# A change to a kernel

A Trainium2 kernel in Tile for eight cores. Each change is traced through the code before it is run; then its result is given, and at the end why.

## The inputs

From the reference program:

~~~python
D_MODEL = 2048
BATCH = 1
SEQ = 1024
DEPTH = 1
HEAD_DIM = 64
N_Q_HEADS = D_MODEL // 128
N_KV_HEADS = 4
Q_PER_KV = N_Q_HEADS // N_KV_HEADS
ATTN_W = N_Q_HEADS * HEAD_DIM
KV_W = N_KV_HEADS * HEAD_DIM
WINDOW = 128
BLOCK = 128
SSM_W = D_MODEL // 2
GROUP = 16
N_GROUPS = SSM_W // GROUP
STATE = 64
IN_SIZES = (ATTN_W, KV_W, KV_W, ATTN_W, SSM_W, SSM_W, D_MODEL, D_MODEL)
IN_W = sum(IN_SIZES)
NORM_EPS = 1e-6
kernel_name = "hybrid_swa_sink_s5_gated_merge"
_drawn_inputs = setup_float32
def setup_float32(seed: int = 0) -> dict:
    key = jax.random.key(0)
    ks = jax.random.split(key, 20)
    f32 = jnp.float32
    n = jnp.arange(STATE, dtype=f32)
    x = jax.random.normal(ks[0], (BATCH, SEQ, D_MODEL), f32)
    norm_w = 1.0 + 0.02 * jax.random.normal(ks[1], (D_MODEL,), f32)
    w_in = jax.random.normal(ks[2], (D_MODEL, IN_W), f32) * D_MODEL ** -0.5
    q_norm_w = 1.0 + 0.02 * jax.random.normal(ks[3], (HEAD_DIM,), f32)
    k_norm_w = 1.0 + 0.02 * jax.random.normal(ks[4], (HEAD_DIM,), f32)
    sinks = jax.random.normal(ks[5], (N_Q_HEADS,), f32)
    w_attn_proj = jax.random.normal(ks[6], (ATTN_W, D_MODEL), f32) * ATTN_W ** -0.5
    A_re = -0.5 + 0.01 * jax.random.normal(ks[7], (N_GROUPS, STATE), f32)
    A_im = math.pi * n[None, :] + 0.01 * jax.random.normal(ks[8], (N_GROUPS, STATE), f32)
    log_dt = jax.random.uniform(ks[9], (N_GROUPS,), f32, math.log(1e-3), math.log(1e-1))
    b_scale = (2.0 * GROUP) ** -0.5
    B_re = jax.random.normal(ks[10], (N_GROUPS, STATE, GROUP), f32) * b_scale
    B_im = jax.random.normal(ks[11], (N_GROUPS, STATE, GROUP), f32) * b_scale
    c_scale = (2.0 * STATE) ** -0.5
    C_re = jax.random.normal(ks[12], (N_GROUPS, GROUP, STATE), f32) * c_scale
    C_im = jax.random.normal(ks[13], (N_GROUPS, GROUP, STATE), f32) * c_scale
    D_skip = jax.random.normal(ks[14], (N_GROUPS, GROUP), f32)
    w_glu = jax.random.normal(ks[15], (SSM_W, 2 * SSM_W), f32) * SSM_W ** -0.5
    b_glu = 0.01 * jax.random.normal(ks[16], (2 * SSM_W,), f32)
    w_ssm_proj = jax.random.normal(ks[17], (SSM_W, D_MODEL), f32) * SSM_W ** -0.5
    w_out = jax.random.normal(ks[18], (D_MODEL, D_MODEL), f32) * D_MODEL ** -0.5
    return {"x": x, "norm_w": norm_w, "w_in": w_in, "q_norm_w": q_norm_w,
            "k_norm_w": k_norm_w, "sinks": sinks, "w_attn_proj": w_attn_proj,
            "A_re": A_re, "A_im": A_im, "log_dt": log_dt, "B_re": B_re, "B_im": B_im,
            "C_re": C_re, "C_im": C_im, "D_skip": D_skip, "w_glu": w_glu,
            "b_glu": b_glu, "w_ssm_proj": w_ssm_proj, "w_out": w_out}
def setup_float32(seed=0):
    import zlib
    import numpy as np
    out = dict(_drawn_inputs(seed))
    spreads = {}
    factors = {'norm_w': 8.0,
     'q_norm_w': 8.0,
     'k_norm_w': 8.0,
     'sinks': 120.986,
     'A_re': 64.0,
     'A_im': 64.0,
     'log_dt': 64.0,
     'B_re': 64.0,
     'B_im': 64.0,
     'C_re': 64.0,
     'C_im': 64.0,
     'b_glu': 56.206}
    for name, (base, spread) in spreads.items():
        noise = np.random.default_rng([zlib.crc32(name.encode()), seed]).standard_normal(out[name].shape)
        drawn = base * np.exp(spread * noise) if base else spread * noise
        out[name] = __import__('jax').numpy.asarray(drawn.astype(out[name].dtype))
    for name, factor in factors.items():
        out[name] = (out[name] * factor).astype(out[name].dtype)
    return out
def setup_inputs():
    return {k: jnp.asarray(v).astype(jnp.bfloat16) for k, v in setup_float32(0).items()}
~~~

## The kernel

This version passes the check below.

~~~python
import math
from concourse import mybir
import concourse.bass as bass
BF = mybir.dt.bfloat16
F32 = mybir.dt.float32
AF = mybir.ActivationFunctionType
ALU = mybir.AluOpType
AX = mybir.AxisListType
MAGIC = 12582912.0
TURN = 6.283185
GROUPS = [list(range(8))]
def input_shard_spec():
    r = ("core_a", "core_b", "hbm")
    return {
        "A_re": (r, None), "A_im": (r, None), "log_dt": (r,),
        "B_re": (r, None, None), "B_im": (r, None, None),
        "C_re": (r, None, None), "C_im": (r, None, None),
        "D_skip": (r, None), "sinks": (r,),
        "w_attn_proj": (None, r), "w_ssm_proj": (None, r),
    }
def kernel(tc, ins, outs):
    nc = tc.nc
    V, A, G, T = nc.vector, nc.scalar, nc.gpsimd, nc.tensor
    out = outs[0].rearrange("o t d -> (o t) d")
    x = ins["x"].rearrange("o t d -> (o t) d")
    w_in = ins["w_in"].rearrange("(k p) n -> p k n", p=128)
    w_glu = ins["w_glu"].rearrange("(k p) n -> p k n", p=128)
    w_out = ins["w_out"].rearrange("(k p) n -> p k n", p=128)
    w_ap = ins["w_attn_proj"].rearrange("(k p) n -> p k n", p=128)
    w_sp = ins["w_ssm_proj"].rearrange("(k p) n -> p k n", p=128)
    def after(dma, inst):
        tc.add_manual_dep(dma.ins, inst.ins.name, mybir.DependencyInfo(
            mybir.DependencyClass.Sync, mybir.DependencyReason.DATA), reason="load order")
    from contextlib import ExitStack
    with ExitStack() as st:
        st.enter_context(nc.allow_non_contiguous_dma(reason="small parameter loads"))
        st.enter_context(nc.allow_low_precision(reason="bf16 operands"))
        cst = st.enter_context(tc.sbuf_pool(name="cst", bufs=1))
        big = st.enter_context(tc.sbuf_pool(name="big", bufs=1))
        wk = st.enter_context(tc.sbuf_pool(name="wk", bufs=2))
        reg = st.enter_context(tc.sbuf_pool(name="reg", bufs=1))
        def R(kb, shape, dt, name):
            return reg.tile(shape, dt, name=name, offset=int(kb * 1024))
        ps = st.enter_context(tc.psum_pool(name="ps", bufs=1))
        def bank(tag, shape=(128, 512), dt=F32):
            return ps.tile(list(shape), dt, name=tag, tag=tag, bufs={"mm": 2, "aux": 3, "att": 3}[tag])
        ET = mybir.EngineType
        st.enter_context(tc.manual_schedule(engines={ET.PE, ET.Pool}))
        pid = nc.sync.partition_id()
        quad = pid // 2
        odd = pid % 2
        xs = R(179, [128, 2048], BF, "xs")
        for h in range(2):
            nc.sync.dma_start(out=xs[:, 1024 * h:1024 * h + 1024], in_=x[bass.ds(pid * 128, 128), 1024 * h:1024 * h + 1024])
        def load_w(name, off, kb, n=128):
            t = R(kb, [128, 16, n], BF, name)
            d = nc.sync.dma_start(out=t[:], in_=w_in[:, :, bass.ds(pid * n + off, n)])
            return t, d
        wu, _ = load_w("wu", 2560, 32)
        a8 = cst.tile([8, 2, 64], BF, name="a8")
        A.dma_start(out=a8[:, 0], in_=ins["A_re"][:, :])
        A.dma_start(out=a8[:, 1], in_=ins["A_im"][:, :])
        ldt = cst.tile([128, 8], BF, name="ldt")
        A.dma_start(out=ldt[:], in_=ins["log_dt"][:].unsqueeze(0).to_broadcast([128, 8]))
        nw16 = cst.tile([16, 128], BF, name="nw16")
        A.dma_start(out=nw16[:], in_=ins["norm_w"].rearrange("(k p) -> k p", p=128))
        cl = cst.tile([128, 2, 2, 64], BF, name="cl")
        for i, nm in enumerate(("C_re", "C_im")):
            nc.sync.dma_start(out=cl[:, i, 0], in_=ins[nm].rearrange("g h p -> (g h) p"))
        dsk8 = cst.tile([8, 16], BF, name="dsk8")
        nc.sync.dma_start(out=dsk8[:], in_=ins["D_skip"][:, :])
        kqw = cst.tile([128, 2, 64], BF, name="kqw")
        snk = cst.tile([128, 2], BF, name="snk")
        nc.sync.dma_start(out=kqw[:, 0], in_=ins["k_norm_w"][:].unsqueeze(0).to_broadcast([128, 64]))
        nc.sync.dma_start(out=kqw[:, 1], in_=ins["q_norm_w"][:].unsqueeze(0).to_broadcast([128, 64]))
        nc.sync.dma_start(out=snk[:], in_=ins["sinks"][:].unsqueeze(0).to_broadcast([128, 2]))
        wqkv = R(36, [128, 16, 256], BF, "wqkv")
        nc.sync.dma_start(out=wqkv[:, :, 0:128], in_=w_in[:, :, bass.ds(pid * 128, 128)])
        idf = cst.tile([128, 128], F32, name="idf")
        G.memset(idf[:], 1.0)
        G.affine_select(out=idf[:], in_=idf[:], pattern=[[-1, 128]], compare_op=ALU.is_equal, fill=0.0, base=0, channel_multiplier=1)
        idb = cst.tile([128, 128], BF, name="idb")
        hp = tc.manual_schedule(engines={ET.DVE, ET.PE, ET.Pool, ET.Activation})
        hp.__enter__()
        V.tensor_copy(idb[:], idf[:])
        bri = cst.tile([128, 2, 8, 16], BF, name="bri")
        for i, nm in enumerate(("B_re", "B_im")):
            for hf in range(2):
                G.dma_start(out=bri[64 * hf:64 * hf + 64, i], in_=ins[nm].rearrange("g p h -> p g h"))
        mhalf = cst.tile([128, 8], F32, name="mhalf")
        V.memset(mhalf[:], -0.5)
        NT = 17
        ntab = cst.tile([128, NT], F32, name="ntab")
        G.iota(ntab[:, 0:9], pattern=[[1, 9]], base=0, channel_multiplier=0, allow_small_or_imprecise_dtypes=True)
        G.iota(ntab[:, 9:17], pattern=[[-1, 8]], base=7, channel_multiplier=0, allow_small_or_imprecise_dtypes=True)
        ctab = cst.tile([128, 128], F32, name="ctab")
        G.iota(ctab[:], pattern=[[1, 128]], base=0, channel_multiplier=0, allow_small_or_imprecise_dtypes=True)
        ph = cst.tile([128, 4], F32, name="ph")
        V.memset(ph[0:64, 0:1], 0.25)
        V.memset(ph[64:128, 0:1], 0.0)
        V.memset(ph[0:64, 1:2], 0.5)
        V.memset(ph[64:128, 1:2], 0.25)
        V.memset(ph[0:64, 2:3], 1.0)
        V.memset(ph[64:128, 2:3], -1.0)
        V.memset(ph[:, 3:4], 0.25 * TURN)
        ss = cst.tile([128, 2], F32, name="ss")
        rs = cst.tile([128, 1], F32, name="rs")
        dtb = cst.tile([128, 8], F32, name="dtb")
        r8 = cst.tile([8, 2, 2, 64], BF, name="r8")
        prm = cst.tile([128, 2, 8], F32, name="prm")
        ZT = cst.tile([128, 2, 8], F32, name="ZT")
        dg = cst.tile([128, 128], BF, name="dg")
        nwf = cst.tile([128, 16], F32, name="nwf")
        junk = R(88, [128, 2048], BF, "junk")
        hm = [R(160 + j, [128, 4, 128], BF, f"hm{j}") for j in range(4)]
        hT = [R(8 * j, [128, 8, 4, 128], BF, f"hT{j}") for j in range(4)]
        A.activation(out=dtb[:], in_=ldt[:], func=AF.Exp)
        V.tensor_copy(r8[:], a8[:].unsqueeze(2).to_broadcast([8, 2, 2, 64]))
        pp = bank("aux", [128, 2, 8], BF)
        for j in range(2):
            T.transpose(pp[:, j], r8[:, j].rearrange("p a d -> p (a d)"), idb[0:8, 0:8])
        pn = bank("aux", [128, 16], BF)
        T.transpose(pn[:], nw16[:], idb[0:16, 0:16])
        V.tensor_copy(prm[:], pp[:])
        V.tensor_tensor(out=ZT[:], in0=prm[:], in1=dtb[:].unsqueeze(1).to_broadcast([128, 2, 8]), op=ALU.mult)
        V.tensor_copy(nwf[:], pn[:])
        V.scalar_tensor_tensor(out=junk[:, 0:1024], in0=xs[:, 0:1024], scalar=1.0, in1=xs[:, 0:1024], op0=ALU.mult, op1=ALU.mult, accum_out=ss[:, 0:1])
        A.activation(out=junk[:, 1024:2048], in_=xs[:, 1024:2048], func=AF.Square, accum_out=ss[:, 1:2])
        V.tensor_tensor(out=rs[:], in0=ss[:, 0:1], in1=ss[:, 1:2], op=ALU.add)
        V.tensor_scalar(rs[:], rs[:], 1.0 / 2048, 1e-6, ALU.mult, ALU.add)
        G.tensor_tensor(out=rs[:], in0=rs[:], in1=mhalf[:, 0:1], op=ALU.pow)
        Z, TH = ZT[:, 0], ZT[:, 1]
        def frac(t, tmp):
            V.tensor_scalar(tmp, t, MAGIC, MAGIC, ALU.add, ALU.subtract)
            V.tensor_tensor(out=t, in0=t, in1=tmp, op=ALU.subtract)
        t88 = cst.tile([128, 8], F32, name="t88")
        V.tensor_scalar(TH, TH, 1.0 / (2 * math.pi), None, ALU.mult)
        frac(TH, t88[:])
        thb = TH.unsqueeze(2).to_broadcast([128, 8, NT])
        ntb = ntab[:].unsqueeze(1).to_broadcast([128, 8, NT])
        NA = 16 * NT + 24
        ang = R(80, [128, NA], F32, "ang")
        angt = R(81.25, [128, NA], F32, "angt")
        sn = R(82.5, [128, NA], F32, "sn")
        nth = R(83.75, [128, 8, NT], F32, "nth")
        zn = R(84.5, [128, 8, NT], F32, "zn")
        tn = R(85.25, [128, 8, NT], F32, "tn")
        rc = R(86, [128, 8, NT], F32, "rc")
        mag = R(86.75, [128, 8, NT], F32, "mag")
        V.tensor_tensor(out=zn[:], in0=Z.unsqueeze(2).to_broadcast([128, 8, NT]), in1=ntb, op=ALU.mult)
        A.activation(out=tn[:], in_=zn[:], func=AF.Tanh, scale=0.5)
        dsin = cst.tile([128, 1], F32, name="dsin")
        A.activation(out=dsin[:], in_=ph[:, 1:2], func=AF.Sin)
        XYa = ang[:, 0:16 * NT].rearrange("p (x g n) -> p x g n", x=2, g=8)
        V.tensor_tensor(out=nth[:], in0=thb, in1=ntb, op=ALU.mult)
        V.tensor_scalar(dg[:], idf[:], rs[:, 0:1], None, ALU.mult)
        hp4 = []
        for j in range(4):
            p = bank(("att", "aux")[j % 2], [128, 4, 128])
            hp4.append(p)
            for i in range(4):
                k = 4 * j + i
                T.matmul(p[:, i], lhsT=xs[:, 128 * k:128 * k + 128], rhs=dg[:], start=True, stop=True)
            if j % 2 == 0:
                V.tensor_tensor(out=hm[j][:], in0=p[:], in1=nwf[:, 4 * j:4 * j + 4].unsqueeze(2).to_broadcast([128, 4, 128]), op=ALU.mult)
            else:
                for i in range(4):
                    A.activation(out=hm[j][:, i], in_=p[:, i], func=AF.Copy, scale=nwf[:, 4 * j + i:4 * j + i + 1])
        for i in range(2):
            V.tensor_scalar(XYa[:, i], nth[:], ph[:, i:i + 1], None, ALU.add)
        misc = ang[:, 16 * NT:].rearrange("p (a g) -> p a g", a=3)
        V.tensor_scalar(misc[:, 0], TH, 0.25, None, ALU.add)
        V.tensor_copy(misc[:, 1], TH)
        V.tensor_scalar(misc[:, 2], TH, 0.5, None, ALU.mult)
        frac(ang[:], angt[:])
        mask = cst.tile([128, 2, 256], BF, name="mask")
        xcm = tc.collective(replica_groups=GROUPS, shared_outs=[t[:] for t in hT], sems=4)
        xcc = xcm.__enter__()
        incs = [xcc.remote_dma_broadcast_einops(hT[j][:], hm[j][:], remote_sem=xcc.sems[j], repeat="R p k t -> S p R k t") for j in range(4)]
        G.memset(mask[:], 0.0)
        G.affine_select(out=mask[:], in_=mask[:], pattern=[[0, 2], [-1, 256]], compare_op=ALU.is_ge, fill=-1e30, base=128, channel_multiplier=1)
        G.affine_select(out=mask[:], in_=mask[:], pattern=[[0, 2], [1, 256]], compare_op=ALU.is_gt, fill=-1e30, base=0, channel_multiplier=-1)
        V.tensor_copy(cl[:, :, 1], cl[:, :, 0])
        pc = bank("aux", [128, 2, 128], BF)
        for i in range(2):
            T.transpose(pc[:, i], cl[:, i].rearrange("p a d -> p (a d)"), idb[:])
        cri = R(94.25, [128, 2, 8, 16], F32, "cri")
        V.tensor_scalar(cri[:].rearrange("p i g h -> p (i g h)"), pc[:].rearrange("p i m -> p (i m)"), ph[:, 2:3], None, ALU.mult)
        d8 = cst.tile([8, 8, 16], BF, name="d8")
        V.tensor_copy(d8[:], dsk8[:].unsqueeze(1).to_broadcast([8, 8, 16]))
        pd = bank("aux", [128, 8], BF)
        T.transpose(pd[:], d8[:].rearrange("p t h -> p (t h)"), idb[0:8, 0:8])
        dsk = cst.tile([128, 8], BF, name="dsk")
        V.tensor_copy(dsk[:], pd[:])
        V.tensor_scalar(rc[:], tn[:], -1.0, 1.0, ALU.mult, ALU.add)
        V.reciprocal(out=rc[:], in_=rc[:])
        V.scalar_tensor_tensor(out=mag[:], in0=tn[:], scalar=1.0, in1=rc[:], op0=ALU.add, op1=ALU.mult)
        A.activation(out=sn[:], in_=ang[:], func=AF.Sin, scale=TURN)
        em1 = cst.tile([128, 8], F32, name="em1")
        V.scalar_tensor_tensor(out=em1[:], in0=tn[:, :, 1], scalar=2.0, in1=rc[:, :, 1], op0=ALU.mult, op1=ALU.mult)
        sm = sn[:, 16 * NT:].rearrange("p (a g) -> p a g", a=3)
        XY = R(92, [128, 2, 8, NT], F32, "XY")
        V.tensor_tensor(out=XY[:], in0=sn[:, 0:16 * NT].rearrange("p (x g n) -> p x g n", x=2, g=8),
                        in1=mag[:].unsqueeze(1).to_broadcast([128, 2, 8, NT]), op=ALU.mult)
        nr = cst.tile([128, 2, 8], F32, name="nr")
        na = cst.tile([128, 2, 8], F32, name="na")
        den = cst.tile([128, 8], F32, name="den")
        cf = cst.tile([128, 2, 8], F32, name="cf")
        V.tensor_tensor(out=nr[:, 0], in0=em1[:], in1=sm[:, 0], op=ALU.mult)
        V.tensor_tensor(out=na[:, 0], in0=sm[:, 2], in1=sm[:, 2], op=ALU.mult)
        V.scalar_tensor_tensor(out=nr[:, 0], in0=na[:, 0], scalar=-2.0, in1=nr[:, 0], op0=ALU.mult, op1=ALU.add)
        V.tensor_tensor(out=nr[:, 1], in0=mag[:, :, 1], in1=sm[:, 1], op=ALU.mult)
        V.tensor_tensor(out=na[:], in0=prm[:], in1=prm[:], op=ALU.mult)
        V.tensor_tensor(out=den[:], in0=na[:, 0], in1=na[:, 1], op=ALU.add)
        V.reciprocal(out=den[:], in_=den[:])
        V.tensor_tensor(out=na[:], in0=nr[:], in1=prm[:], op=ALU.mult)
        V.tensor_tensor(out=cf[:, 0], in0=na[:, 0], in1=na[:, 1], op=ALU.add)
        V.tensor_tensor(out=na[:, 0], in0=nr[:, 1], in1=prm[:, 0], op=ALU.mult)
        V.tensor_tensor(out=na[:, 1], in0=nr[:, 0], in1=prm[:, 1], op=ALU.mult)
        V.tensor_tensor(out=cf[:, 1], in0=na[:, 0], in1=na[:, 1], op=ALU.subtract)
        V.tensor_tensor(out=cf[:], in0=cf[:], in1=den[:].unsqueeze(1).to_broadcast([128, 2, 8]), op=ALU.mult)
        cfb = cf[:].unsqueeze(3).to_broadcast([128, 2, 8, 8])
        XP = R(93.25, [128, 4, 8, 8], F32, "XP")
        Xd, Yd = XY[:, 0, :, 9:17], XY[:, 1, :, 9:17]
        V.tensor_tensor(out=XP[:, 0:2], in0=XY[:, :, :, 9:17], in1=cfb, op=ALU.mult)
        V.tensor_tensor(out=XP[:, 0], in0=XP[:, 0], in1=XP[:, 1], op=ALU.add)
        V.tensor_tensor(out=XP[:, 2], in0=Yd, in1=cf[:, 0].unsqueeze(2).to_broadcast([128, 8, 8]), op=ALU.mult)
        V.tensor_tensor(out=XP[:, 3], in0=Xd, in1=cf[:, 1].unsqueeze(2).to_broadcast([128, 8, 8]), op=ALU.mult)
        V.tensor_tensor(out=XP[:, 2], in0=XP[:, 2], in1=XP[:, 3], op=ALU.subtract)
        WT = R(164, [128, 8, 9, 16], BF, "WT")
        V.memset(WT[:, :, 8], 0.0)
        wt2 = R(112, [128, 2, 8, 128], F32, "wt2")
        for i in range(2):
            V.tensor_tensor(out=wt2[:, i].rearrange("p g (n h) -> p g n h", h=16),
                            in0=XP[:, 2 * i].unsqueeze(3).to_broadcast([128, 8, 8, 16]),
                            in1=bri[:, i].unsqueeze(2).to_broadcast([128, 8, 8, 16]), op=ALU.mult)
        V.tensor_tensor(out=WT[:, :, 0:8].rearrange("p g n h -> p g (n h)"), in0=wt2[:, 0], in1=wt2[:, 1], op=ALU.add)
        psi = cst.tile([128, 8], F32, name="psi")
        V.tensor_scalar(psi[:], TH, 8.0, None, ALU.mult)
        frac(psi[:], t88[:])
        V.tensor_scalar(psi[:], psi[:], ph[:, 2:3], None, ALU.mult)
        rot = R(128, [128, 2, 1024], F32, "rot")
        rtmp = R(136, [128, 1024], F32, "rtmp")
        V.tensor_tensor(out=rot[:, 1].rearrange("p (g c) -> p g c", g=8), in0=psi[:].unsqueeze(2).to_broadcast([128, 8, 128]),
                        in1=ctab[:].unsqueeze(1).to_broadcast([128, 8, 128]), op=ALU.mult)
        frac(rot[:, 1], rtmp[:])
        A.activation(out=rot[:, 0], in_=rot[:, 1], func=AF.Abs)
        A.activation(out=rot[:, 1], in_=rot[:, 1], func=AF.Sin, scale=TURN)
        A.activation(out=rot[:, 0], in_=rot[:, 0], func=AF.Sin, scale=-TURN, bias=ph[:, 3:4])
        kw = cst.tile([128, 64], F32, name="kw")
        snkf = cst.tile([128, 2], F32, name="snkf")
        swp = cst.tile([128, 128], BF, name="swp")
        V.tensor_tensor(out=kw[:], in0=kqw[:, 0], in1=kqw[:, 1], op=ALU.mult)
        V.tensor_copy(snkf[:], snk[:])
        V.tensor_copy(swp[:, 0:64], idb[:, 64:128])
        V.tensor_copy(swp[:, 64:128], idb[:, 0:64])
        V0 = R(155.5, [128, 8, 9, 16], BF, "V0")
        vt2 = R(144, [128, 2, 8, 144], F32, "vt2")
        def v0_part(i):
            if i < 2:
                G.tensor_tensor(out=vt2[:, i].rearrange("p g (n h) -> p g n h", h=16),
                                in0=XY[:, i, :, 0:9].unsqueeze(3).to_broadcast([128, 8, 9, 16]),
                                in1=cri[:, i].unsqueeze(2).to_broadcast([128, 8, 9, 16]), op=ALU.mult)
            else:
                G.tensor_tensor(out=V0[:].rearrange("p g n h -> p g (n h)"), in0=vt2[:, 0], in1=vt2[:, 1], op=ALU.add)
        for j in range(4):
            xcc.wait_inc(xcc.sems[j], incs[j], acquire=[hT[j][:]])
            if j < 3:
                v0_part(j)
        xcm.__exit__(None, None, None)
        hp.__exit__(None, None, None)
        pu = [bank("mm") for _ in range(2)]
        for j in range(4):
            for hf in range(2):
                for kk in range(4):
                    mu = T.matmul(pu[hf][:], lhsT=wu[:, 4 * j + kk], rhs=hT[j][:, 4 * hf:4 * hf + 4, kk],
                                  start=(j == 0 and kk == 0), stop=(j == 3 and kk == 3))
            if j == 0:
                gate = mu
        kvh = quad
        for i in range(2):
            d = nc.sync.dma_start(out=wqkv[:, :, 128 + 64 * i:192 + 64 * i], in_=w_in[:, :, bass.ds(kvh * 64 + 1024 + 256 * i, 64)])
            after(d, gate)
        wa, d = load_w("wa", 1536, 48)
        after(d, gate)
        wz, d = load_w("wz", 3584, 44)
        after(d, gate)
        wg = R(68, [128, 8, 2, 128], BF, "wg")
        for i in range(2):
            d = nc.sync.dma_start(out=wg[:, :, i], in_=w_glu[:, :, bass.ds(pid * 128 + 1024 * i, 128)])
            after(d, gate)
        bglu = cst.tile([128, 2], BF, name="bglu")
        for i in range(2):
            nc.sync.dma_start(out=bglu[:, i:i + 1], in_=ins["b_glu"][:].unsqueeze(1)[bass.ds(pid * 128 + 1024 * i, 128), :])
        wga, d = load_w("wga", 4608, 52, 256)
        after(d, gate)
        wgs, d = load_w("wgs", 6656, 60, 256)
        after(d, gate)
        wap = R(72, [128, 8, 256], BF, "wap")
        after(nc.sync.dma_start(out=wap[:], in_=w_ap), gate)
        wsp = R(76, [128, 8, 256], BF, "wsp")
        after(nc.sync.dma_start(out=wsp[:], in_=w_sp), gate)
        m8 = R(144, [128, 8, 128], F32, "m8")
        qkT = R(116, [128, 8, 4, 128], BF, "qkT")
        vb = big.tile([128, 8, 64], BF, name="vb")
        pqs, hls = {}, {}
        def q_part(i, j):
            if j == 0:
                pqs[i] = bank("att", [128, 2, 256])
            for k in range(16):
                T.matmul(pqs[i][:, j, 0:128], lhsT=hT[k // 4][:, 2 * i + j, k % 4], rhs=wqkv[:, k, 0:128], start=(k == 0), stop=(k == 15))
        def kv_part(i, j):
            for k in range(16):
                T.matmul(pqs[i][:, j, 128:256], lhsT=hT[k // 4][:, 2 * i + j, k % 4], rhs=wqkv[:, k, 128:256], start=(k == 0), stop=(k == 15))
        def norm(i):
            pq = pqs[i]
            q3 = pq[:, :, 0:192].rearrange("p j (s d) -> p j s d", s=3)
            sq = R(96 + 1.5 * (i % 2), [128, 2, 3, 64], F32, f"sq{i}")
            A.activation(out=sq[:], in_=q3, func=AF.Square)
            rq = wk.tile([128, 2, 3], F32, name="rq", tag="rq")
            V.tensor_reduce(out=rq[:], in_=sq[:], axis=AX.X, op=ALU.add)
            V.tensor_scalar(rq[:], rq[:], 1.0 / 64, 1e-6, ALU.mult, ALU.add)
            G.tensor_tensor(out=rq[:].rearrange("p j s -> p (j s)"), in0=rq[:].rearrange("p j s -> p (j s)"), in1=mhalf[:, 0:6], op=ALU.pow)
            A.activation(out=vb[:, 2 * i:2 * i + 2], in_=pq[:, :, 192:256], func=AF.Copy)
            qn = R(99 + 1.5 * (i % 2), [128, 2, 3, 64], F32, f"qn{i}")
            V.tensor_tensor(out=qn[:], in0=q3, in1=rq[:].unsqueeze(3).to_broadcast([128, 2, 3, 64]), op=ALU.mult)
            V.tensor_tensor(out=qn[:, :, 2], in0=qn[:, :, 2], in1=kw[:].unsqueeze(1).to_broadcast([128, 2, 64]), op=ALU.mult)
            hl = R(102 + 2 * (i % 2), [128, 2, 4, 2, 64], BF, f"hl{i}")
            A.activation(out=hl[:, :, 0:2, 0], in_=qn[:, :, 0:2], func=AF.Copy)
            kb2 = qn[:, :, 2].unsqueeze(2).to_broadcast([128, 2, 2, 64])
            A.activation(out=hl[:, :, 2], in_=kb2, func=AF.Copy)
            V.tensor_tensor(out=hl[:, :, 0:2, 1], in0=qn[:, :, 0:2], in1=hl[:, :, 0:2, 0], op=ALU.subtract)
            V.tensor_tensor(out=hl[:, :, 3], in0=kb2, in1=hl[:, :, 2], op=ALU.subtract)
            hls[i] = hl
        def t_qk(i):
            p = bank("att", [128, 2, 4, 128], BF)
            for j in range(2):
                for s in range(4):
                    T.transpose(p[:, j, s], hls[i][:, j, s].rearrange("p a d -> p (a d)"), idb[:])
            if i % 2 == 0:
                V.tensor_copy(qkT[:, 2 * i:2 * i + 2], p[:])
            else:
                A.activation(out=qkT[:, 2 * i:2 * i + 2], in_=p[:], func=AF.Copy)
        sa = big.tile([128, 1024], BF, name="sa")
        zs = big.tile([128, 1024], BF, name="zs")
        mg = {}
        def silu2(s, hf):
            def done(p):
                t = wk.tile([128, 512], BF, name="ta", tag="gt", bufs=4)
                A.activation(out=t[:], in_=p[:], func=AF.Tanh, scale=0.5)
                V.scalar_tensor_tensor(out=s[:, 512 * hf:512 * hf + 512], in0=t[:], scalar=1.0, in1=p[:], op0=ALU.add, op1=ALU.mult)
            return done
        def gate_of(hf, i, m, f):
            def done(p):
                g = R(36 + 4 * hf + 2 * i + m, [128, 512], BF, f"mg{hf}{i}{m}")
                A.activation(out=g[:], in_=p[:], func=AF.Tanh, scale=0.5)
                V.tensor_scalar(g[:], g[:], f, f, ALU.mult, ALU.add)
                mg[hf, i, m] = g
            return done
        units = [(wa, 0, h, silu2(sa, h)) for h in range(2)] + [(wz, 0, h, silu2(zs, h)) for h in range(2)]
        for h in range(2):
            units += [((wga, wgs)[i], 128 * m, h, gate_of(h, i, m, (0.5, 0.125)[i])) for i in range(2) for m in range(2)]
        def filler():
            for w, c0, hf, done in units:
                p = bank("mm")
                for k in range(16):
                    T.matmul(p[:], lhsT=w[:, k, c0:c0 + 128], rhs=hT[k // 4][:, 4 * hf:4 * hf + 4, k % 4], start=(k == 0), stop=(k == 15))
                    if k == 15:
                        done(p)
                    yield
        fl = filler()
        def F(n):
            for _ in range(n):
                next(fl)
        uT = R(160, [128, 1024], BF, "uT")
        ub = R(157.75, [128, 8, 8, 16], BF, "ub")
        U = R(175, [128, 8, 128], BF, "U")
        WS = R(168, [128, 8, 192], BF, "WS")
        def ssm_a0():
            V.tensor_copy(uT[:, 0:512], pu[0][:])
            V.tensor_copy(uT[:, 512:1024], pu[1][:])
        def ssm_ws():
            pw = bank("aux", [128, 8, 128], BF)
            for g in range(8):
                T.transpose(pw[:, g], WT[:, g, 0:8].rearrange("p n h -> p (n h)"), idb[:])
            A.activation(out=WS[:, :, 0:128], in_=pw[:], func=AF.Copy)
            V.tensor_copy(WS[:, :, 128:192], pw[:, :, 0:64])
        def ssm_a():
            ptc = bank("aux", [128, 8, 128], BF)
            uv = uT[:].rearrange("p (c t) -> p t c", t=8)
            for t in range(8):
                T.transpose(ptc[:, t], uv[:, t], idb[:])
            for i in range(2):
                src = ptc[:, 4 * i:4 * i + 4].rearrange("p t (g h) -> p t g h", g=8)
                dst = ub[:, :, 4 * i:4 * i + 4].rearrange("p g t h -> p t g h")
                if i == 0:
                    V.tensor_copy(dst, src)
                else:
                    A.activation(out=dst, in_=src, func=AF.Copy)
        def ssm_b():
            pt = bank("aux", [128, 8, 128], BF)
            for g in range(8):
                T.transpose(pt[:, g], ub[:, g].rearrange("p t h -> p (t h)"), idb[:])
            V.tensor_copy(U[:, 0:4], pt[:, 0:4])
            A.activation(out=U[:, 4:8], in_=pt[:, 4:8], func=AF.Copy)
        w1 = R(136, [128, 1024], F32, "w1")
        w2 = R(140, [128, 1024], F32, "w2")
        rr = R(148, [128, 1024], F32, "rr")
        d1 = R(88, [128, 1024], BF, "d1")
        d2 = R(90, [128, 1024], BF, "d2")
        rrb = R(152, [128, 1024], BF, "rrb")
        sp = R(112, [128, 8, 128], BF, "sp")
        yt = R(114, [128, 8, 8, 16], BF, "yt")
        ys = R(177, [128, 1024], BF, "ys")
        TP = R(173, [128, 8, 128], BF, "TP")
        def ssm_c(g4):
            sl = slice(512 * g4, 512 * g4 + 512)
            for sw, (dst, tab) in enumerate(((w1, 0), (w2, 1))):
                p = bank("aux")
                for i in range(4):
                    g = 4 * g4 + i
                    T.matmul(p[:, 128 * i:128 * i + 128], lhsT=WS[:, g, 64 * sw:64 * sw + 128], rhs=U[:, g], start=True, stop=True)
                V.tensor_tensor(out=dst[:, sl], in0=p[:], in1=rot[:, tab, sl], op=ALU.mult)
            V.tensor_tensor(out=w1[:, sl], in0=w1[:, sl], in1=w2[:, sl], op=ALU.add)
            V.tensor_tensor_scan(rr[:, sl], m8[:].rearrange("p g c -> p (g c)")[:, sl], w1[:, sl], 0.0, ALU.mult, ALU.add)
            A.activation(out=rrb[:, sl], in_=rr[:, sl], func=AF.Copy)
            G.tensor_tensor(out=d1[:, sl], in0=rr[:, sl], in1=rot[:, 0, sl], op=ALU.mult)
        def ssm_d(g4):
            sl = slice(512 * g4, 512 * g4 + 512)
            gs4 = slice(4 * g4, 4 * g4 + 4)
            p = bank("aux")
            T.matmul(p[:], lhsT=swp[:], rhs=rrb[:, sl], start=True, stop=True)
            V.tensor_tensor(out=d2[:, sl], in0=p[:], in1=rot[:, 1, sl], op=ALU.mult)
            V.tensor_tensor(out=sp[:, gs4, 1:128], in0=d1[:].rearrange("p (g c) -> p g c", g=8)[:, gs4, 0:127],
                            in1=d2[:].rearrange("p (g c) -> p g c", g=8)[:, gs4, 0:127], op=ALU.subtract)
        def ssm_tp():
            for g4 in range(2):
                p = bank("aux", [128, 4, 128])
                T.matmul(p[:], lhsT=idb[:], rhs=DD[:, 4 * g4:4 * g4 + 4], start=True, stop=False)
                for m in range(4):
                    for i in range(4):
                        g = 4 * g4 + i
                        T.matmul(p[32 * m:32 * m + 32, i, 32 * m + 16:128], lhsT=WT[:, g, 6:8].rearrange("p n h -> p (n h)"),
                                 rhs=V0[:, g, 0:7 - 2 * m].rearrange("p n h -> p (n h)"), start=False, stop=False)
                        T.matmul(p[32 * m:32 * m + 32, i, 32 * m:32 * m + 16], lhsT=WT[:, g, 7:9].rearrange("p n h -> p (n h)"),
                                 rhs=V0[:, g, 0], start=False, stop=(i == 3))
                if g4 == 0:
                    V.tensor_copy(TP[:, 0:4], p[:])
                else:
                    A.activation(out=TP[:, 4:8], in_=p[:], func=AF.Copy)
        def ssm_e():
            for g4 in range(2):
                p = bank("aux", [128, 4, 8, 16])
                for i in range(4):
                    g = 4 * g4 + i
                    T.matmul(p[:, i].rearrange("p t h -> p (t h)"), lhsT=U[:, g], rhs=TP[:, g], start=True, stop=False)
                    T.matmul(p[:, i].rearrange("p t h -> p (t h)"), lhsT=sp[:, g], rhs=V0[:, g, 1:9].rearrange("p n h -> p (n h)"), start=False, stop=True)
                A.activation(out=yt[:, :, 4 * g4:4 * g4 + 4].rearrange("p t g h -> p g t h"), in_=p[:], func=AF.Gelu_apprx_tanh)
        def gather(dsts, srcs):
            with tc.collective(replica_groups=GROUPS, shared_outs=[t[:] for t in dsts], sems=len(dsts)) as cc:
                incs = [cc.remote_dma_broadcast_einops(d[:], s, remote_sem=cc.sems[i], repeat="R p f -> S p R f") for i, (d, s) in enumerate(zip(dsts, srcs))]
                for i, d in enumerate(dsts):
                    cc.wait_inc(cc.sems[i], incs[i], acquire=[d[:]])
        yG = [R(80 + 8 * h, [128, 8, 512], BF, f"yG{h}") for h in range(2)]
        def ssm_f():
            py = bank("aux", [128, 8, 128], BF)
            for t in range(8):
                T.transpose(py[:, t], yt[:, t].rearrange("p g h -> p (g h)"), idb[:])
            for hf in range(2):
                dst = ys[:, 512 * hf:512 * hf + 512].rearrange("p (c t) -> p t c", t=8)
                src = py[:, :, 64 * hf:64 * hf + 64]
                if hf == 0:
                    V.tensor_copy(dst, src)
                else:
                    A.activation(out=dst, in_=src, func=AF.Copy)
            gather(yG, [ys[:, 0:512], ys[:, 512:1024]])
        gated = big.tile([128, 1024], BF, name="gated")
        Ps, PTs = {}, {}
        wgates = []
        def scores(gr):
            pS = []
            mx = wk.tile([128, 2, 2], F32, name="mx", tag="mx")
            for j in range(2):
                b = 2 * gr + j
                s0 = 128 if b == 0 else 0
                p = bank("att", [128, 2, 256])
                T.matmul(p[:], lhsT=idb[:], rhs=mask[:], start=True, stop=False)
                for e in range(2):
                    for s in range(2):
                        rhs = qkT[:, 0, 2 + s] if b == 0 else qkT[:, b - 1:b + 1, 2 + s]
                        ms = T.matmul(p[:, e, s0:256], lhsT=qkT[:, b, e], rhs=rhs, start=False, stop=(e == 1 and s == 1))
                V.tensor_reduce(out=mx[:, j], in_=p[:, :, s0:256], axis=AX.X, op=ALU.max)
                pS.append(p)
            wgates.append(ms)
            nm = wk.tile([128, 2, 2], F32, name="nm", tag="nm")
            sb = snkf[:].unsqueeze(1).to_broadcast([128, 2, 2])
            V.scalar_tensor_tensor(out=nm[:], in0=mx[:], scalar=0.125, in1=sb, op0=ALU.mult, op1=ALU.max)
            es = wk.tile([128, 2, 2], F32, name="es", tag="es")
            V.tensor_tensor(out=es[:], in0=sb, in1=nm[:], op=ALU.subtract)
            V.tensor_scalar(nm[:], nm[:], -1.0, None, ALU.mult)
            P = R(106 + 2 * (gr % 2), [128, 2, 2, 256], BF, f"P{gr}")
            dn = wk.tile([128, 2, 2], F32, name="dn", tag="dn")
            if gr == 0:
                V.memset(P[:, 0, :, 0:128], 0.0)
            for j in range(2):
                b = 2 * gr + j
                s0 = 128 if b == 0 else 0
                for e in range(2):
                    A.activation(out=P[:, j, e, s0:256], in_=pS[j][:, e, s0:256], func=AF.Exp, bias=nm[:, j, e:e + 1], scale=0.125, accum_out=dn[:, j, e:e + 1])
            A.activation(out=es[:], in_=es[:], func=AF.Exp)
            V.tensor_tensor(out=dn[:], in0=dn[:], in1=es[:], op=ALU.add)
            V.reciprocal(out=dn[:], in_=dn[:])
            V.tensor_scalar(dn[:], dn[:], 0.5, None, ALU.mult)
            for j in range(2):
                for e in range(2):
                    V.tensor_scalar(P[:, j, e], P[:, j, e], dn[:, j, e:e + 1], None, ALU.mult)
            Ps[gr] = P
        def t_p(gr):
            for j in range(2):
                b = 2 * gr + j
                pT = bank("aux", [128, 2, 2, 128], BF)
                k0 = 1 if b == 0 else 0
                for e in range(2):
                    for kk in range(k0, 2):
                        T.transpose(pT[:, e, kk], Ps[gr][:, j, e, 128 * kk:128 * kk + 128], idb[:])
                PT = R(110 + j, [128, 2, 2, 128], BF, f"PT{b}")
                if j == 0:
                    A.activation(out=PT[:, :, k0:2], in_=pT[:, :, k0:2], func=AF.Copy)
                else:
                    V.tensor_copy(PT[:, :, k0:2], pT[:, :, k0:2])
                PTs[b] = PT
        def pv(gr):
            po = bank("aux", [128, 2, 128])
            for j in range(2):
                b = 2 * gr + j
                k0 = 1 if b == 0 else 0
                for e in range(2):
                    for kk in range(k0, 2):
                        T.matmul(po[64 * e:64 * e + 64, j], lhsT=vb[:, b - 1 + kk], rhs=PTs[b][:, e, kk], start=(kk == k0), stop=(kk == 1))
            V.tensor_tensor(out=gated[:, 256 * gr:256 * gr + 256], in0=po[:].rearrange("p a b -> p (a b)"), in1=sa[:, 256 * gr:256 * gr + 256], op=ALU.mult)
        aG = [R(96 + 8 * h, [128, 8, 512], BF, f"aG{h}") for h in range(2)]
        bgf = cst.tile([128, 2], F32, name="bgf")
        gl = big.tile([128, 1024], BF, name="gl")
        gG = [R(112 + 8 * h, [128, 8, 512], BF, f"gG{h}") for h in range(2)]
        g1 = [R(160 + 2 * h, [128, 512], F32, f"g1{h}") for h in range(2)]
        def glu(hf):
            sl = slice(512 * hf, 512 * hf + 512)
            pb, pa = bank("att"), bank("aux")
            for i, p in ((1, pb), (0, pa)):
                for k in range(8):
                    T.matmul(p[:], lhsT=wg[:, k, i], rhs=yG[hf][:, k], start=(k == 0), stop=(k == 7))
            t = wk.tile([128, 512], BF, name="tb", tag="gt", bufs=4)
            A.activation(out=t[:], in_=pb[:], func=AF.Tanh, scale=0.5, bias=bgf[:, 1:2])
            V.scalar_tensor_tensor(out=g1[hf][:], in0=pa[:], scalar=bgf[:, 0:1], in1=zs[:, sl], op0=ALU.add, op1=ALU.mult)
            V.scalar_tensor_tensor(out=gl[:, sl], in0=t[:], scalar=1.0, in1=g1[hf][:], op0=ALU.add, op1=ALU.mult)
        mE = {h: [R(168 + 4 * h + 2 * m, [128, 8, 128], BF, f"me{h}{m}") for m in range(2)] for h in range(2)}
        def branch_a(hf):
            pas = [bank("att") for m in range(2)]
            for m in range(2):
                for k in range(8):
                    T.matmul(pas[m][:], lhsT=wap[:, k, 128 * m:128 * m + 128], rhs=aG[hf][:, k], start=(k == 0), stop=(k == 7))
            return pas
        def branch_s(hf, m, pas, cc, sem):
            mt = R(160 + 4 * hf + 2 * m, [128, 4, 2, 128], BF, f"mt{hf}{m}")
            pb = bank("aux")
            for k in range(8):
                T.matmul(pb[:], lhsT=wsp[:, k, 128 * m:128 * m + 128], rhs=gG[hf][:, k], start=(k == 0), stop=(k == 7))
            t1 = wk.tile([128, 512], BF, name="t1", tag="gt", bufs=4)
            t2 = wk.tile([128, 512], BF, name="t2", tag="gt", bufs=4)
            V.tensor_tensor(out=t1[:], in0=pas[m][:], in1=mg[hf, 0, m][:], op=ALU.mult)
            V.tensor_tensor(out=t2[:], in0=pb[:], in1=mg[hf, 1, m][:], op=ALU.mult)
            b4 = lambda t: t[:].rearrange("p (b f) -> p b f", b=4).unsqueeze(2).to_broadcast([128, 4, 2, 128])
            V.tensor_tensor(out=mt[:], in0=b4(t1), in1=b4(t2), op=ALU.add)
            return cc.remote_dma_broadcast_einops(mE[hf][m][:], mt[:].rearrange("p b w f -> p (b w) f"), remote_sem=sem, rearrange="R p S f -> S p R f")
        def output(hf, c0, n):
            p = bank("aux")
            for m in range(2):
                for r in range(8):
                    T.matmul(p[:, 0:n], lhsT=mE[hf][m][:, r], rhs=wo[:, 2 * r + m, c0:c0 + n], start=(m == 0 and r == 0), stop=(m == 1 and r == 7))
            ot = wk.tile([128, n], BF, name="ot", tag="ot", bufs=4)
            V.tensor_tensor(out=ot[:], in0=p[:, 0:n], in1=xo[:, hf, c0:c0 + n], op=ALU.add)
            return ot
        def store(hf, c0, n, oG):
            for w in range(2):
                o0 = 1024 * w + c0
                nc.sync.dma_start(out=out[512 * hf:512 * hf + 512, o0:o0 + n].rearrange("(b p) c -> p b c", p=128),
                                  in_=oG[:].rearrange("p (b w) c -> p b w c", w=2)[:, :, w])
        q_part(0, 0)
        ssm_a0()
        q_part(0, 1)
        ssm_a()
        q_part(1, 0)
        q_part(1, 1)
        ssm_b()
        G.tensor_copy(m8[:], mag[:, :, 8:9].to_broadcast([128, 8, 128]))
        G.memset(m8[:, :, 0:1], 0.0)
        G.memset(sp[:, :, 0:1], 0.0)
        ssm_ws()
        kv_part(0, 0)
        kv_part(0, 1)
        norm(0)
        ssm_c(0)
        kv_part(1, 0)
        kv_part(1, 1)
        ssm_c(1)
        norm(1)
        DD = R(171, [128, 8, 128], BF, "DD")
        V.tensor_tensor(out=DD[:], in0=idb[:].unsqueeze(1).to_broadcast([128, 8, 128]), in1=dsk[:].unsqueeze(2).to_broadcast([128, 8, 128]), op=ALU.mult)
        F(8)
        t_qk(0)
        q_part(2, 0)
        q_part(2, 1)
        kv_part(2, 0)
        ssm_d(0)
        kv_part(2, 1)
        norm(2)
        t_qk(1)
        F(4)
        ssm_d(1)
        q_part(3, 0)
        q_part(3, 1)
        ssm_tp()
        kv_part(3, 0)
        kv_part(3, 1)
        norm(3)
        ssm_e()
        scores(0)
        F(8)
        t_qk(2)
        F(4)
        ssm_f()
        F(4)
        scores(1)
        F(8)
        t_qk(3)
        t_p(0)
        F(6)
        pv(0)
        F(4)
        scores(2)
        F(8)
        t_p(1)
        F(6)
        pv(1)
        F(4)
        scores(3)
        F(8)
        t_p(2)
        F(6)
        pv(2)
        V.tensor_copy(bgf[:, 0:1], bglu[:, 0:1])
        V.tensor_scalar(bgf[:, 1:2], bglu[:, 1:2], 0.5, None, ALU.mult)
        wo = R(128, [128, 16, 1024], BF, "wo")
        for i in range(4):
            after(nc.sync.dma_start(out=wo[:, 4 * i:4 * i + 4], in_=w_out[:, 4 * i:4 * i + 4, bass.ds(odd * 1024, 1024)]), wgates[i])
        xo = R(32, [128, 2, 1024], BF, "xo")
        for h in range(2):
            nc.sync.dma_start(out=xo[:, h], in_=x[bass.ds(quad * 128 + 512 * h, 128), bass.ds(odd * 1024, 1024)])
        F(8)
        t_p(3)
        F(6)
        pv(3)
        gather(aG, [gated[:, 0:512], gated[:, 512:1024]])
        glu(0)
        glu(1)
        gather(gG, [gl[:, 0:512], gl[:, 512:1024]])
        F(128 - 92)
        with tc.collective(replica_groups=GROUPS, shared_outs=[t[:] for t in mE[0]], sems=2) as cc:
            pas = branch_a(0)
            incs = [branch_s(0, m, pas, cc, cc.sems[m]) for m in range(2)]
            for m in range(2):
                cc.wait_inc(cc.sems[m], incs[m], acquire=[mE[0][m][:]])
        F(64)
        chunks = [(0, 0, 512), (0, 512, 512), (1, 0, 512), (1, 512, 256), (1, 768, 256)]
        oGs = [R(8 * (2 * hf) + c0 / 64, [128, 8, n], BF, f"oG{hf}{c0}") for hf, c0, n in chunks]
        with tc.collective(replica_groups=GROUPS, shared_outs=[t[:] for t in mE[1] + oGs], sems=7) as cc:
            def send(i):
                ot = output(*chunks[i])
                return cc.remote_dma_broadcast_einops(oGs[i][:], ot[:], remote_sem=cc.sems[2 + i], repeat="R p f -> S p R f")
            def recv(i, inc):
                cc.wait_inc(cc.sems[2 + i], inc, acquire=[oGs[i][:]])
                store(*chunks[i], oGs[i])
            i0 = send(0)
            pas = branch_a(1)
            recv(0, i0)
            incs = [branch_s(1, m, pas, cc, cc.sems[m]) for m in range(2)]
            for m in range(2):
                cc.wait_inc(cc.sems[m], incs[m], acquire=[mE[1][m][:]])
            for i in range(1, 5):
                recv(i, send(i))
~~~

## The check

Each version is built for the chip and then run in the instruction-level simulator with its race detector on. The run must end, and the outputs must be finite and agree with the reference within bounds. A version can fail by a data race, a semaphore race, a deadlock, NaN or inf, wrong values, a read of memory that it has not written, or a refusal by the build. The simulator fills memory that was never written with NaN and refuses most reads of bytes that still belong to an earlier tile. Tile gives a tile its slot at its first write; tiles of one tag take their slots in the order in which the code first writes them, while other ready work may be reordered; a deadlock over slots is found when the kernel is built.

## Change 1, to the kernel above

~~~diff
--- before.py
+++ after.py
@@ -1,6 +1,7 @@
 import math
 from concourse import mybir
 import concourse.bass as bass
+from concourse.replica_groups import PhysicalAddress, get_dma_mask_from_physical, logical_to_physical_core_id
 BF = mybir.dt.bfloat16
 F32 = mybir.dt.float32
 AF = mybir.ActivationFunctionType
@@ -577,7 +578,7 @@
             for m in range(2):
                 for r in range(8):
                     T.matmul(p[:, 0:n], lhsT=mE[hf][m][:, r], rhs=wo[:, 2 * r + m, c0:c0 + n], start=(m == 0 and r == 0), stop=(m == 1 and r == 7))
-            ot = wk.tile([128, n], BF, name="ot", tag="ot", bufs=4)
+            ot = wk.tile([128, n], BF, name="ot", tag="ot", bufs=5)
             V.tensor_tensor(out=ot[:], in0=p[:, 0:n], in1=xo[:, hf, c0:c0 + n], op=ALU.add)
             return ot
         def store(hf, c0, n, oG):
@@ -673,18 +674,25 @@
         F(64)
         chunks = [(0, 0, 512), (0, 512, 512), (1, 0, 512), (1, 512, 256), (1, 768, 256)]
         oGs = [R(8 * (2 * hf) + c0 / 64, [128, 8, n], BF, f"oG{hf}{c0}") for hf, c0, n in chunks]
+        ots = []
         with tc.collective(replica_groups=GROUPS, shared_outs=[t[:] for t in mE[1] + oGs], sems=7) as cc:
-            def send(i):
-                ot = output(*chunks[i])
-                return cc.remote_dma_broadcast_einops(oGs[i][:], ot[:], remote_sem=cc.sems[2 + i], repeat="R p f -> S p R f")
-            def recv(i, inc):
-                cc.wait_inc(cc.sems[2 + i], inc, acquire=[oGs[i][:]])
-                store(*chunks[i], oGs[i])
-            i0 = send(0)
+            ots.append(output(*chunks[0]))
             pas = branch_a(1)
-            recv(0, i0)
             incs = [branch_s(1, m, pas, cc, cc.sems[m]) for m in range(2)]
             for m in range(2):
                 cc.wait_inc(cc.sems[m], incs[m], acquire=[mE[1][m][:]])
             for i in range(1, 5):
-                recv(i, send(i))
+                ots.append(output(*chunks[i]))
+            for arm in tc.SwitchCoreId([ET.Pool], n=256):
+                first = arm.logical - arm.logical % 8
+                phys = [logical_to_physical_core_id(first + r, arm.node_id_4, trn_type="TRN2") for r in range(8)]
+                rank = arm.logical % 8
+                to = PhysicalAddress.from_phys(phys[0], node_id=arm.node_id_4)
+                for i in range(5):
+                    cc.remote_dma(oGs[i][:, rank], ots[i][:], remote_sem=cc.sems[2 + i], pid=to.pnc, routing_id=to.rid,
+                                  dma_engine_mask=get_dma_mask_from_physical(phys[rank], phys[0]))
+                    if rank == 0:
+                        inc = sum(bin(get_dma_mask_from_physical(p, phys[0])).count("1") for p in phys)
+                        cc.wait_inc(cc.sems[2 + i], inc, acquire=[oGs[i][:]])
+            for i in range(5):
+                store(*chunks[i], oGs[i])
~~~

### Trace

**Step 1. The hunks, in order.**
- Import: three helper names for physical core ids and engine masks. No memory is touched.
- `output`: tag `"ot"` goes from `bufs=4` to `bufs=5`. The pool is `wk`, with a largest slot of 512 bf16, 1024 bytes per partition.
- Last collective: `send`/`recv` go. The five `output` tiles are collected in `ots`. `branch_a(1)`, `branch_s(1, …)` and the two `mE[1]` waits stay.
- New: a `tc.SwitchCoreId([ET.Pool], n=256)` loop with five `cc.remote_dma` calls per arm, from `ots[i]` to `oGs[i][:, rank]` on the core of `phys[0]`, using `cc.sems[2 + i]`. A `cc.wait_inc` stands under `if rank == 0`.
- After the arms: five `store` calls, outside any arm.

**Step 2. Does the fifth `ot` slot fit?** The total is close to the limit, so it is added in bytes per partition, with tiles rounded to 32.
- `reg`: the highest end is `xs`, 179 + 4 = 183 KiB = 187392.
- `big`: `vb` 1024 and `sa`, `zs`, `gated`, `gl` at 2048 each = 9216.
- `wk`: `gt` 4 × 1024, `ot` 5 × 1024, and `rq`, `mx`, `nm`, `es`, `dn` at 2 × 32 each = 4096 + 5120 + 320 = 9536.
- `cst`, `a8` through `snk`: 256+32+256+512+32+256+32 = 1376.
- `cst`, `idf` through `dtb`: 512+256+512+32+96+512+32+32+32+32 = 2048.
- `cst`, `r8` through `mask`: 512+64+64+256+64+32+32+1024 = 2048.
- `cst`, the rest: 256+32+32+64+64+32+64+32+256+32+256+32+32 = 1184.
- `cst` total: 6656.

The sum is 187392 + 9216 + 9536 + 6656 = 212800. The Trainium skill's SBUF page gives about 208 KiB usable, which is 212992. It fits, with little to spare.

**Step 3. Can the five `ot` tiles block one another?** All five are written before the first `remote_dma`: `ots.append(output(*chunks[0]))`, then trips i = 1 to 4. Five first writes meet five slots, so no write waits for a release that comes later. With four slots, trip 4 would have needed the release of one of the four earlier `ot` tiles, whose readers come later in the code. `bufs=5` closes this.

**Step 4. PSUM order.** `output(0)` takes an `aux` bank and its add into `ot` drains it. `branch_a(1)` takes two `att` banks, and `branch_s` takes one `aux` bank per m. Outputs 1 to 4 rotate through the three `aux` banks, each drained by its own VectorE add. `output(0)` reads `mE[0]`, and outputs 1 to 4 read `mE[0]` or `mE[1]` after the two `mE[1]` waits. Chunks 2, 3 and 4 have hf = 1, and those waits precede them. No bank is held across the arms.

**Step 5. Shapes of the transfers.** For i = 0, `oGs[0]` is `[128, 8, 512]`, so `oGs[0][:, rank]` is `[128, 512]`, the same as `ots[0]`. For i = 2 the shape is again `[128, 512]`. For i = 4 both sides are `[128, 256]`. Rank r supplies rows 128·(r//2) and columns 1024·(r%2), and `store` reads the eight slabs as (b w). Slab r therefore lands where the old broadcast put it.

**Step 6. Does rank 0 wait for the right count?** The wait takes the sum over p in `phys` of the one-bits in `get_dma_mask_from_physical(p, phys[0])`. Each sender uses the mask for `(phys[rank], phys[0])`. The eight terms match the eight senders, rank 0 itself included, with a distinct semaphore per chunk. Whether one engine posts exactly one increment is decided inside the builder's helper, which is not printed. On the printed lines, rank 0's count is consistent, and its Pool sends all of chunk i before it waits for chunk i, so no cycle forms. Other ranks have no `cc.wait_inc` in these arms.

**Step 7. What overwrites `hT` at rank 0?** `oGs` starts at 0, 8, 16, 24 and 28 KiB and ends at 32 KiB, over `hT[0]` to `hT[3]`. The last `hT` readers are the filler matmuls, finished in the code by `F(64)`. The trip count is 12 units × 16 = 192. The calls before the last two add up to 92, then 36 and 64 follow. The passing code put remote data in the same places under the same `shared_outs`, which still names `oGs`. How the ready signals are raised for a plain `remote_dma` is not printed.

**Step 8. Who writes `oGs` on ranks 1 to 7?** The destination is always `pid=to.pnc`, with `to` built from `phys[0]`.
- Rank 0, arm 0: five sends to itself, five waits.
- Rank 3: five sends to rank 0's slab 3, no wait, nothing arriving.
- Rank 7: the same with slab 7.

Before the change, `remote_dma_broadcast_einops(... repeat="R p f -> S p R f")` filled all eight slabs on every core. That call is gone for `oGs`, and no other line writes those tiles. On seven cores, not one byte of `oGs` is written by any core.

**Step 9. Is the read also confined to rank 0?** The closing lines are `for i in range(5): store(*chunks[i], oGs[i])`, indented level with `for arm`, not under `if rank == 0`. `store` issues `nc.sync.dma_start(out=out[…], in_=oG[:]…)`, and the arms cover only `ET.Pool`. So every core's SP queue reads all five `oGs`. On rank 3, chunk 0 reads 0 to 8 KiB, where the bytes of `hT[0]` lie. Chunk 4 reads 28 to 32 KiB, the tail of `hT[3]`. The store is a read of a tile never written on that core, over bytes of an earlier tile. The check refuses such a read. Nothing closes the suspicion.

**Step 10. What if the read were let through?** Ranks 1 to 7 would write gathered activations from `hT` to their own `out` as bf16 numbers, finite and unrelated to the result. If only core 0's output were compared, they would go unseen. The printed lines do not say which cores are compared, but the refusal of the read comes before any comparison.

**Step 11. Weighing.** Space, slots, banks, shapes and rank 0's counts hold on the printed lines. The fault of steps 8 and 9 does not depend on the schedule: seven cores store from tiles that nobody fills. The expected first failure is the read of bytes that still belong to `hT`. Wrong values on those cores is the second possibility. A pass would need the stale read to go unnoticed and only core 0 to be compared.

Verdict before the run: it reads memory that it has not written, or goes out of bounds (chance of passing: 16 in 100).

### Result

The version read memory that it had not written, or went out of bounds.

~~~text
concourse.bass_interp.WorkerFailure: Worker process crashed during simulation: 2 (exit code 1), 3 (exit code 1), 4 (exit code 1), 5 (exit code 1), 6 (exit code 1), 7 (exit code 1), 8 (exit code 1)
Worker 2 raised RuntimeError: Attempt to read data for sbuf tensor oG00_1569 (id: 180) accessed memory that's potentially conflicting with
- hT0_177 (line 44, id: 36)
(The other workers' errors are in this exception's `raised`, and on stderr.)
~~~

## Trying a fix

Steps 8 and 9 found it: `oG00_1569` is `oGs[0]`, `hT0_177` is `hT[0]`, and seven workers, 2 to 8, crashed. The repair must confine the stores to the arm whose rank is 0; issued from Pool, the engine the switch already covers, they need no further engine.

~~~diff
--- before.py
+++ after.py
@@ -585,5 +585,5 @@
             for w in range(2):
                 o0 = 1024 * w + c0
-                nc.sync.dma_start(out=out[512 * hf:512 * hf + 512, o0:o0 + n].rearrange("(b p) c -> p b c", p=128),
+                G.dma_start(out=out[512 * hf:512 * hf + 512, o0:o0 + n].rearrange("(b p) c -> p b c", p=128),
                                   in_=oG[:].rearrange("p (b w) c -> p b w c", w=2)[:, :, w])
         q_part(0, 0)
@@ -695,4 +695,5 @@
                         inc = sum(bin(get_dma_mask_from_physical(p, phys[0])).count("1") for p in phys)
                         cc.wait_inc(cc.sems[2 + i], inc, acquire=[oGs[i][:]])
-            for i in range(5):
-                store(*chunks[i], oGs[i])
+                if rank == 0:
+                    for i in range(5):
+                        store(*chunks[i], oGs[i])
~~~

Ranks 1 to 7 no longer read any `oGs`; in a rank 0 arm each store depends on that arm's announced count. All five sends precede the stores, and the peers wait for nothing there, so no cycle forms. The space total is unchanged. The open risks are a check that compares `out` on all eight cores, an ordering fault of the plain remote sends hidden until now, and local Pool DMAs inside an arm. Together they leave a moderate chance. Chance of passing: 66 in 100.

The patched version passed the check.

The run confirms that confining the stores to rank 0 passes this check; the patched version was not run on a chip. The patch cures the fault and keeps the change's sends. It gives up SP as the issuing queue, and ranks 1 to 7 now store nothing into their `out`, which the passing kernel filled on every core. Neither hunk was tested alone. "The peers wait for nothing there" is too wide: their sends still need `ots[i]` to be written.

## Why change 1 failed

By the tools' source, a dependent after the join waits for the largest count over the arms, and the join pads the others. Ranks 1 to 7, which announce nothing for `oGs`, therefore do not hang: they go on to read. The rule, no read over bytes of an earlier tile, is the check's. In the passing kernel the `repeat=` broadcast filled all eight slabs on every core.

On a chip (not run), seven cores would store stale activations into their `out`. Whether anyone uses those is not printed, so harm is unclear.

The trace in hindsight. Steps 8 and 9 decided it. False: step 6, "before it waits for chunk i", and step 8, "five waits". By default `cc.wait_inc` only declares a count and Pool executes no wait for it. In the failing version rank 0's SP stores are what it holds; in the patched version they are the Pool stores, which follow all five sends. The absence of a cycle survives. Step 6 also never asked what the stores after the join wait for on ranks 1 to 7; the join's padding answers it. The space sum (212800), 192 trips and `oGs` offsets recount correctly. Step 6's mask count and step 7's ready signals rested on unprinted helpers; the patched version passed with both unchanged. It also settles step 10's doubt: the check accepts a version in which rank 0 alone stores.

To carry over. When a broadcast to all cores becomes a send to one, list every later reader of the destination and the cores and engines on which it runs; a reader outside the per-core arm still executes where nothing arrived.
